# A change to a kernel

A Trainium2 kernel in Tile. Each change is traced through the code before it is run; then its result is given, and at the end why.

## The inputs

From the reference program:

~~~python
D_MODEL = 1024
BATCH = 1
SEQ = 256
DEPTH = 1
GRID_W = 64
CTX_LEN = 256
MLA_HEADS = 8
MLA_NOPE = 64
MLA_ROPE = 32
MLA_QK = MLA_NOPE + MLA_ROPE
MLA_V = 64
Q_LORA = 384
KV_LORA = 256
NA_HEADS = 8
NA_DIM = 64
NA_WIN_H = 8
NA_WIN_W = 16
MIX_WIDTH = MLA_HEADS * MLA_V + NA_HEADS * NA_DIM
Q_COLS = Q_LORA + NA_HEADS * NA_DIM
KV_COLS = KV_LORA + MLA_ROPE + 2 * NA_HEADS * NA_DIM
N_GROUPS = 4
EXPERTS_PER_GROUP = 4
N_EXPERTS = N_GROUPS * EXPERTS_PER_GROUP
TOP_K_IN_GROUP = 2
D_EXPERT = 512
Q_BLOCK = 128
ROPE_THETA = 10000.0
NORM_EPS = 1e-6
MASK_VALUE = -1e30
CHUNK = 64
D_MIX = D_MODEL
HEAD_DIM = 64
N_HEADS_A = 8
N_HEADS_B = 8
D_A = N_HEADS_A * HEAD_DIM
D_B = N_HEADS_B * HEAD_DIM
SG_BLOCK = 128
D_FF = 2816
CONV_W = 3
EPS = 1e-6
D_IN = 2 * D_A + 3 * D_B + N_HEADS_B
_drawn_inputs = setup_inputs
def setup_inputs(seed=0):
    out = dict(first_inputs(seed))
    for name, value in second_inputs(seed + 1).items():
        if name != "x":
            out[name + "_2"] = value
    return out
def setup_inputs(seed=0):
    import zlib
    import numpy as np
    out = dict(_drawn_inputs(seed))
    spreads = {}
    factors = {'b_mod': 2.728,
     'norm_attn_g': 8.0,
     'norm_ffn_g': 4.956,
     'q_a_norm_g': 8.0,
     'kv_a_norm_g': 8.0,
     'na_rel_bias': 4.467,
     'b_router_group': 8.0,
     'b_router_expert': 8.0,
     'norm_mix_g_2': 3.508,
     'sg_ln_g_2': 7.938,
     'norm_ffn_g_2': 11.191,
     'b_conv_2': 22.955,
     'norm_final_g_2': 21.554,
     'sg_b_2': 3.254}
    for name, (base, spread) in spreads.items():
        noise = np.random.default_rng([zlib.crc32(name.encode()), seed]).standard_normal(out[name].shape)
        drawn = base * np.exp(spread * noise) if base else spread * noise
        out[name] = __import__('jax').numpy.asarray(drawn.astype(out[name].dtype))
    for name, factor in factors.items():
        out[name] = (out[name] * factor).astype(out[name].dtype)
    return out
~~~

## The kernel

This version passes the check below. Parts that the changes do not touch are left out, as marked.

~~~python
# ... lines 1 to 5 stand in the diff
from concourse import mybir
F32 = mybir.dt.float32
F32R = mybir.dt.float32r
I32 = mybir.dt.int32
AF = mybir.ActivationFunctionType
OP = mybir.AluOpType
AX = mybir.AxisListType
PSUM = bass.MemoryType.PSUM
P = 128
D = 1024
KD = 8
T = 256
EPS = 1e-6
NEG = -1e30
NE = 16
CAP = 64
# ... lines 22 to 26 left out
        self.at, self.parts, self.n = {}, [], 0
# ... lines 28 to 32 left out
        self.at[name] = (self.n, self.n + a.shape[1])
# ... lines 34 to 37 left out
def _consts():
    c, ca, cz = Cols(), Cols(), Cols()
    f = np.float32
    c.add("ident", np.eye(P, dtype=f))
# ... lines 42 to 62 left out
    c.add("slot", np.broadcast_to(np.arange(CAP, dtype=f) - f(1000.0), (P, CAP)))
# ... lines 64 to 83 left out
NA_MOD = [0, 2, 4, 6, 8, 10, 12, 14]
MOD_END = 3
MOD_END1 = 1
NA_FROM = 8
MLA_MOD = []
MLA_MOE = [1, 1, 1, 1, 1, 1, 1, 1, 0, 0, 0, 0, 1, 1]
ON_POOL = (5, 7)
PRE_AT = (0, 2)
# ... lines 92 to 97 stand in the diff
DELAY_FROM = NF - 2
LASTCUT = 94
KIND = [1] * 9 + [0, 0, 1, 0, 0, 2, 2, 2, 3, 3, 4, 1]
FIRST = "m0 m1 w0 w3"
WARM = 30
EARLY = ("x0 j4 g0 x1 r0 c0 s0 h0 pA g1 j1 c1 h1 pB A0 g2 A1 c2 h2 g3 B0 B1 c3 h3 A2 B2 pC g4 C0 C1 B3 c4 g5 h4 A3 C2 A4 c5 h5 B4 C3 g6 A5 c6 g7 h6 B5 C4 l0 A6 c7 h7 "
         "B6 C5 B7 A7 C6 C7")
MANUAL = {mybir.EngineType.PE}
# ... lines 106 to 108 left out
def layout(i):
# ... lines 110 to 158 left out
    we = np.empty((NE, 6, P, 2048), np.float32)
    we[:, 0:2] = g["w_gate"][0].reshape(NE, 2, 4, P, 512).transpose(0, 1, 3, 2, 4).reshape(NE, 2, P, 2048)
    we[:, 2:4] = g["w_up"][0].reshape(NE, 2, 4, P, 512).transpose(0, 1, 3, 2, 4).reshape(NE, 2, P, 2048)
    we[:, 4:6] = g["w_down"][0].reshape(NE, 2, 2, P, 1024).transpose(0, 1, 3, 2, 4).reshape(NE, 2, P, 2048)
    out["wE"] = we
# ... lines 164 to 179 left out
    out["gfin"] = np.ascontiguousarray(g["norm_final_g_2"].reshape(1, D))
    return out
def build(tc, xT, cT, consts, constsA, constsZ, vec, wmod, wA, relb, wE, wC, sgw, sgb, sgln, gfin, out, dbg=None):
# ... lines 183 to 185 left out
    mm = nc.tensor.matmul
# ... lines 187 to 190 left out
    with ExitStack() as top:
        def pool(st, name, bufs=1, side="left", **kw):
# ... lines 193 to 199 left out
        psp = top.enter_context(tc.tile_pool(name="psp", bufs=8, space=PSUM))
        top.enter_context(tc.manual_schedule(engines=MANUAL))
        X = cp.tile([P, KD, T], F32, name="X")
# ... lines 203 to 206 left out
        nc.sync.dma_start(X, xT)
        nc.gpsimd.dma_start(C[:, :ccut], consts[:, :ccut])
        ones = cp.tile([P, P], F32, name="ones")
        nc.vector.memset(ones, 1.0)
# ... lines 211 to 216 left out
        nc.scalar.activation(junk, eps, AF.Silu)
# ... lines 218 to 223 left out
        ident = cst("ident")
# ... lines 225 to 228 left out
        def bank():
            return psp.tile([P, 512], F32, name=nm_("b"), tag="b")
        order_only = mybir.DependencyInfo(mybir.DependencyClass.NoSync, mybir.DependencyReason.DATA)
        complete = mybir.DependencyInfo(mybir.DependencyClass.Sync, mybir.DependencyReason.DATA)
        last = [None]
        after = [None]
# ... lines 235 to 237 left out
        def queue(d):
            if last[0] is not None:
                tc.add_manual_dep(d.ins, last[0].ins.name, order_only, reason="loads in order")
            last[0] = d
# ... lines 242 to 244 left out
        def load(src, n=2048, pl=None, cuts=1):
            t = (pl or rawp).tile([P, 2048], F32, name=nm_("raw"), tag="raw")
# ... lines 247 to 253 left out
        def halves(raw, n=2048, slots=None, step=1024, on=None):
            out = []
            for a in range(0, n, step):
# ... lines 257 to 261 left out
                else:
                    hl = slots.tile([P, 2048], F32R, name=nm_("whl"), tag="raw")
                h, l = hl[:, :1024], hl[:, 1024:]
                hc = nc.scalar.copy(h[:, : b - a], raw[:, a:b])
                after[0] = (on or nc.vector).tensor_sub(l[:, : b - a], raw[:, a:b], h[:, : b - a])
                if lowdep:
                    follow(after[0], lowdep[1])
                    if a:
                        follow(hc, lowdep[0])
                if hold:
# ... lines 272 to 274 left out
                    follow(hc, g[0])
# ... lines 276 to 285 left out
        def moe_chunk(i):
            p, r = divmod(i, 12)
            return wE[2 * p + r % 2, r // 2]
# ... lines 289 to 294 left out
        def rstd_cols(sums, n, col):
            nb = sums.shape[-1] // P
            pc = bank()
            for b in range(nb):
                mm(pc[:, b:b + 1], sums[:, b * P:(b + 1) * P], ones[:, 0:1], start=True, stop=True)
            return nc.scalar.activation(col, pc[:, :nb], AF.Sqrt, bias=eps, scale=1.0 / n), nc.vector.reciprocal(col, col)
        def spread(col):
            nb = col.shape[-1]
            pb = bank()
            for b in range(nb):
                mm(pb[:, b * P:(b + 1) * P], col[:, b:b + 1].to_broadcast([P, P]), ident, start=True, stop=True)
            return pb
        sr = ExitStack()
        with ExitStack() as sa:
            ap = pool(sa, "ap")
            big = pool(sr, "big", bufs=BIG, side="right")
            def bigt(shape, name, dt=F32):
                n = int(np.prod(shape[1:]))
                t = big.tile([P, 2048], dt, name=name, tag="raw")
                t = t[:shape[0], :n]
                if len(shape) == 3:
                    return t.rearrange("p (a b) -> p a b", a=shape[1])
                if len(shape) == 4:
                    return t.rearrange("p (a b c) -> p a b c", a=shape[1], b=shape[2])
                return t
            mod2 = cp.tile([P, 32], F32, name="mod2")
# ... lines 321 to 328 left out
            def mod_mm(i, raw):
                hf, k = divmod(i, KD)
                if k == 0:
                    pmod[hf] = bank()
                for j in range(4):
                    mm(pmod[hf][32 * j:32 * j + 32], sil[:, k], raw[:, j * 512:(j + 1) * 512], start=k == 0, stop=k == KD - 1)
# ... lines 335 to 338 left out
            def mod_end(hf):
                while due and due[0][0] < KD * (hf + 1):
                    mod_mm(*due.pop(0))
                rows = ar.tile([P, 512], F32, name=f"rm{hf}", tag="rm", bufs=1)
                nc.vector.tensor_copy(rows, pmod[hf])
                return lambda: mod_cols(hf, rows)
            def mod_cols(hf, rows):
                pt = bank()
                for i in range(4):
                    nc.tensor.transpose(pt[:, i * P:(i + 1) * P], rows[:, i * P:(i + 1) * P], ident)
                src = pt.rearrange("p (i j w) -> p j i w", i=4, w=32)[:, :, :, 0]
                o = hf * 16
                nc.vector.tensor_add(mod2[:, o:o + 16].rearrange("p (j i) -> p j i", i=4), src,
                                     vv("b_mod")[:, 16 + o:32 + o].rearrange("p (j i) -> p j i", i=4))
            oH, oL = pairhl("o")
            with ExitStack() as sp:
                pp = pool(sp, "pp")
                pr = pool(sp, "pr", bufs=2)
                CX = bigt([P, KD, T], "CX")
# ... lines 358 to 364 left out
                silu = nc.scalar.activation(sil[:, :, 0:2], vv("cond").rearrange("p (k r) -> p k r", r=2), AF.Silu)
                pj = bank()
                for k in range(WARM):
                    mm(pj[:, :P], ones, ones, start=True, stop=True)
                sqs_, d = [], silu
                for i, src in enumerate((X, CX)):
                    sq = bigt([P, KD, T], f"sq{i}")
# ... lines 372 to 384 left out
                def sums(i):
                    for b in range(2):
                        for k in range(1 + i):
                            mm(pcol[:, 2 * i + b:2 * i + b + 1], sqs_[i][:, k, b * P:(b + 1) * P], ones[:, 0:1],
                               start=i + b == 0, stop=i + b + k == 3)
                def busy(n):
                    for _ in range(n):
                        mm(pj[:, :T], ones, X[:, 0], start=True, stop=True)
                r1 = pp.tile([P, 768], F32, name="r1", tag="rows3")[:, :512]
                rs_ = [r1]
                def spread_r1(_):
                    rs_[0] = spread(col)
                def rest(_):
# ... lines 398 to 400 left out
                def rstd_first(_):
                    nc.scalar.activation(col, pcol[:, 0:4], AF.Sqrt, bias=eps, scale=1.0 / D)
                    nc.vector.reciprocal(col, col)
                hHt = [bigt([P, 4, 512], f"hH{i}", F32R) for i in range(2)]
                hLt = [bigt([P, 4, 512], f"hL{i}", F32R) for i in range(2)]
# ... lines 406 to 412 left out
                def gemv(c):
                    raw = mraw[c] if c in mraw else load(wmod[c])
                    pms[c] = bank()
                    for k in range(KD):
                        j = 32 * (k % 4)
                        mm(pms[c][j:j + 32, 0:256], sil[:, k], raw[:, k * 256:(k + 1) * 256], start=k < 4, stop=k >= 4)
                def cols(c):
# ... lines 420 to 427 left out
                    nc.vector.tensor_scalar(G[:, c, 2:4], pc[:, 2:4], bs[:, c:c + 1], gA[:, c:c + 1], op0=OP.add, op1=OP.mult)
                def operand(c):
                    d = pr.tile([P, 512], F32, name=f"d{c}", tag="d", bufs=2)
                    r = rs_[0] if c < 2 else r1
                    nc.vector.tensor_mul(d[:, :T], X[:, c], r[:, :T])
                    nc.vector.tensor_mul(d[:, T:], CX[:, c], r[:, T:])
                    acts.append(nc.scalar.activation(d[:, :T], d[:, :T], AF.Identity, scale=G[:, c, 2:3], bias=G[:, c, 0:1]))
                    nc.vector.tensor_scalar(d[:, T:], d[:, T:], G[:, c, 3:4], G[:, c, 1:2], op0=OP.mult, op1=OP.add)
# ... lines 436 to 439 left out
                def ready_w(group):
                    c = {"A": 0, "B": 3, "C": 4}[group]
                    raw = wraw[c] if c in wraw else load(wA[c])
                    lowdep[:] = ops[len(ops) - 1]
                    early[group] = [(hl, bank()) for hl in halves(raw, slots=None if c == 0 else big)]
# ... lines 445 to 498 left out
                for c, g in enumerate("BC"):
                    for j, (hl, ps) in enumerate(early[g]):
                        for hh in range(2):
                            h = 2 * (2 * c + j) + hh
                            own, other = slice(64 * hh, 64 * hh + 64), slice(64 - 64 * hh, 128 - 64 * hh)
# ... lines 504 to 525 left out
                for i, bt in enumerate((bigt([P, 2048], "bias"), bigt([P, 1024], "biasL"))):
                    n = (32, 16)[i]
                    bw = bt.rearrange("p (r c) -> p r c", c=64)
                    for r in range(2):
                        src = bass.AP(relb.tensor, offset=(4 * i + 1 - r) * 8 * BW + 63, ap=[[56 * BW - 1, 64], [BW, n], [1, 64]])
                        d = nc.gpsimd.dma_start(bw[64 * r:64 * r + 64], src)
                        tc.add_manual_dep(d.ins, ops[KD - 1][0].ins.name, complete, reason="behind the first weights")
                    nc.vector.tensor_add(bw, bw, cstA("win").unsqueeze(1).to_broadcast([P, n, 64]))
                    bias.append(bt.rearrange("p (r h c) -> p r h c", h=8, c=64))
                pv = [bank() for _ in range(4)]
                for c in range(4):
# ... lines 537 to 542 left out
                    for kk in range(2):
                        k = 2 * c + kk
                        s = slice(kk * 512, (kk + 1) * 512)
                        for b in range(4):
                            tb = slice(b * P, (b + 1) * P)
# ... lines 548 to 550 left out
                for c in range(2):
                    for j, hl in enumerate(split(wA[5 + c])):
                        ps = proj(hl, 0, T)
                        for hh in range(2):
                            rw = slice(64 * hh, 64 * hh + 64)
                            other = slice(64 - 64 * hh, 128 - 64 * hh)
                            h = 2 * (2 * c + j) + hh
                            for to in (rw, other):
                                nc.scalar.activation(NQH[to, h], ps[rw, :T], AF.Copy, scale=0.125)
                                nc.vector.scalar_tensor_tensor(NQL[to, h], ps[rw, :T], 0.125, NQH[rw, h], op0=OP.mult, op1=OP.subtract)
# ... lines 561 to 564 left out
            KM = [bigt([96, 4, 512], f"KM{i}") for i in range(2)]
            VM = bigt([P, 4, 512], "VM")
            QM = bigt([96, 8, T], "QM")
            for km in KM:
                nc.vector.tensor_copy(km[64:96], kr[0:32].unsqueeze(1).to_broadcast([32, 4, 512]))
            lexp = [None]
            def softmax(ps, n):
                nm = ar.tile([P, 1], F32, name=nm_("nm"), tag="nm", bufs=3)
                nc.vector.tensor_reduce(nm, ps, axis=AX.X, op=OP.max, negate=True)
                rs = ar.tile([P, 1], F32, name=nm_("rs"), tag="rs", bufs=3)
                pt = ar.tile([P, 512], F32, name=nm_("P"), tag="P", bufs=LEAD + 1)
                lexp[0] = nc.scalar.activation(pt[:, :n], ps, AF.Exp, bias=nm, accum_out=rs)
                nc.vector.reciprocal(rs, rs)
                after[0] = nc.vector.tensor_scalar(pt[:, :n], pt[:, :n], rs, None, op0=OP.mult)
                return pt
            class Unit:
                def __init__(self, pair, na, b, hh, group):
                    self.pair, self.na, self.b, self.hh, self.group = pair, na, b, hh, group
                def scores(self):
                    pair, b, hh = self.pair, self.b, self.hh
                    h = 2 * pair + hh
                    tb = slice(b * P, (b + 1) * P)
# ... lines 587 to 600 left out
                def turn(self):
                    pt = bank()
                    for kb in range(4):
                        nc.tensor.transpose(pt[:, kb * P:(kb + 1) * P], self.p[:, kb * P:(kb + 1) * P], ident)
                    self.pS = ar.tile([P, 512], F32, name=nm_("pS"), tag="pS", bufs=4)
                    nc.scalar.copy(self.pS, pt)
            def values(ua, ub):
                pair, b, na = ua.pair, ua.b, ua.na
                tb = slice(b * P, (b + 1) * P)
# ... lines 610 to 648 left out
            def ukv_v(b):
                ps = bank()
                tb = slice(b * P, (b + 1) * P)
# ... lines 652 to 656 left out
            def uq(g):
                ws_ = halves(load(wA[10 + g], 1152), 1152, step=768)
                for b in range(2):
                    pqs[b, g] = bank()
                    tb = slice(b * P, (b + 1) * P)
# ... lines 662 to 667 left out
            def uq_rope(b, g):
                cb = cs[:, b:b + 1].to_broadcast([P, 4, 16])
                sb_ = sn[:, b:b + 1].to_broadcast([P, 4, 16])
# ... lines 671 to 682 left out
            def uq_turn(b, g):
                pt = bank()
                for j in range(4):
                    nc.tensor.transpose(pt[:96, j * P:(j + 1) * P], qts[b, g][:, j], ident)
# ... lines 687 to 715 left out
            bigB = [None]
# ... lines 717 to 719 left out
            def moe_next():
# ... lines 721 to 726 left out
                pl, tag = {1: (big, "raw"), 2: (bigB[-1], "raw"), 3: (wp, "w"), 4: (ho, "tL")}[kind]
                t = pl.tile([P, 2048], F32, name=nm_("raw"), tag=tag)
# ... lines 729 to 735 left out
            def w_out_tile(c0, ks, m, then=None):
                if m % 4 == 0 and c0 + m // 4 not in ws:
                    ws[c0 + m // 4] = halves(w_raw[c0 + m // 4])
                h, l = ws[c0 + m // 4][(m % 4) // 2]
                ps = bank()
                for i, k in enumerate(ks):
                    s = slice((m % 2) * 512 + i * P, (m % 2) * 512 + (i + 1) * P)
                    mm3(ps[:, :T], (h[:, s], l[:, s]), (oH[:, k], oL[:, k]), i == 0, i == 3)
                nc.vector.scalar_tensor_tensor(X[:, m], ps[:, :T], mod2[:, m:m + 1], X[:, m], op0=OP.mult, op1=OP.add)
            def mla_every(i):
                if i in MLA_MOD:
                    mod_step(NA_FROM + len(NA_MOD) + MLA_MOD.index(i))
                for _ in range(MLA_MOE[i] if i < len(MLA_MOE) else 0):
# ... lines 749 to 758 left out
        bigB.append(pool(sb, "bigB", bufs=3))
        mix = bigt([P, 2048], "mix")
# ... lines 761 to 764 left out
        nc.vector.scalar_tensor_tensor(G2, mod2[:, 16:24], 1.0, vv("norm_ffn_g"), op0=OP.add, op1=OP.mult)
        ws[14], ws[15] = halves(w_raw[14]), halves(w_raw[15], slots=bigB[-1])
        wr = vv("w_router").rearrange("p (k n) -> p k n", n=20)
        wrG = sgt[:, 0:160].rearrange("p (k n) -> p k n", n=20)
        nc.vector.tensor_mul(wrG, wr, G2.unsqueeze(2).to_broadcast([P, KD, 20]))
        wrS = sgt[:, 160:320].rearrange("p (k n) -> p k n", n=20)
        nc.vector.tensor_mul(wrS, wr, mod2[:, 8:16].unsqueeze(2).to_broadcast([P, KD, 20]))
        lg0 = bp.tile([P, 20], F32, name="lg0")
        nc.vector.tensor_reduce(lg0, wrS.rearrange("p k n -> p n k"), axis=AX.X, op=OP.add)
        lgs = [bank(), bank()]
        tks = {}
        acc2 = mix[:, 0:T]
        sqs = [mix[:, T:2 * T], mix[:, 2 * T:3 * T]]
        def tile_end(m):
            for b in range(2):
                xb = X[:, m, b * P:(b + 1) * P]
                mm(lgs[b][:, 0:20], xb, wrG[:, m], start=m == 0, stop=m == KD - 1)
        for m in range(8):
# ... lines 783 to 785 left out
            if m == 0:
                nc.scalar.activation(acc2, X[:, m], AF.Square)
            else:
                sq = sqs[m % 2]
                nc.scalar.activation(sq, X[:, m], AF.Square)
                if m < 7:
                    nc.gpsimd.tensor_add(acc2, acc2, sq)
        tile_end(KD - 1)
        for b in range(2):
            mm(lgs[b][:, 32:33], acc2[:, b * P:(b + 1) * P], ones[:, 0:1], start=True, stop=False)
            mm(lgs[b][:, 32:33], sq[:, b * P:(b + 1) * P], ones[:, 0:1], start=False, stop=True)
        pl0 = bank()
        mm(pl0[:, 0:20], ones, lg0, start=True, stop=True)
        nc.vector.tensor_add(lg0, pl0[:, 0:20], vv("b_router"))
        for g in range(2):
            for b in range(2):
                tks[g, b] = bank()
                for k in range(4):
                    nc.tensor.transpose(tks[g, b][:, k * P:(k + 1) * P], X[:, 4 * g + k, b * P:(b + 1) * P], ident)
        ready.extend(moe_next() for _ in range(len(KIND) - moe_q[0]))
        dump("x1", X)
        with sb:
            def small(shape, name, dt=F32):
                return bp.tile([P] + shape, dt, name=name)
            def bc(ap_, n):
                return ap_.unsqueeze(len(ap_.shape)).to_broadcast(list(ap_.shape) + [n])
            col = small([2], "colB")
            for b in range(2):
                sq_ = nc.scalar.activation(col[:, b:b + 1], lgs[b][:, 32:33], AF.Sqrt, bias=eps, scale=1.0 / D)
# ... lines 815 to 817 left out
            for b in range(2):
                nc.vector.scalar_tensor_tensor(L[:, b].rearrange("p g j -> p (g j)"), lgs[b][:, 0:20], col[:, b:b + 1], lg0, op0=OP.mult, op1=OP.add)
# ... lines 820 to 823 left out
            nc.vector.tensor_reduce(mx_, L, axis=AX.X, op=OP.max)
            nc.vector.tensor_sub(L, L, bc(mx_, 4))
            lexp[0] = nc.scalar.activation(ex, L, AF.Exp)
            hT = ho.tile([P, 2, D], F32, name="hT", tag="tH")
            for g in range(2):
                for b in range(2):
                    follow(nc.scalar.activation(hT[:, b, g * 512:(g + 1) * 512], tks[g, b], AF.Copy, scale=col[:, b:b + 1]), lexp[0])
            e1 = small([2, 5, 4], "e1")
            nc.vector.scalar_tensor_tensor(e1, L, 0.0, prio, op0=OP.is_ge, op1=OP.mult)
            nc.vector.tensor_reduce(mx_, e1, axis=AX.X, op=OP.max)
# ... lines 834 to 836 left out
            nc.vector.scalar_tensor_tensor(d2, oh, NEG, L, op0=OP.mult, op1=OP.add)
            mx2 = small([2, 5], "mx2")
            nc.vector.tensor_reduce(mx2, d2, axis=AX.X, op=OP.max)
            nc.vector.tensor_tensor(e1, d2, bc(mx2, 4), op=OP.is_equal)
            nc.vector.tensor_mul(e1, e1, prio)
            nc.vector.tensor_reduce(mx2, e1, axis=AX.X, op=OP.max)
            nc.vector.tensor_tensor(e1, e1, bc(mx2, 4), op=OP.is_equal)
            nc.vector.tensor_add(e1, e1, oh)
            goh = oh[:, :, 0, :]
            top, exe = e1[:, :, 1:5], ex[:, :, 1:5]
            sel = small([2, 4, 4], "sel")
            nc.vector.tensor_mul(sel, top, bc(goh, 4))
# ... lines 849 to 854 stand in the diff
            nc.vector.scalar_tensor_tensor(place, sel, -1000.0, rk[:, 0:32].rearrange("p (b n) -> p b n", b=2), op0=OP.mult, op1=OP.add)
            slot = cst("slot")
            SS = {}
            def slots_of(p):
                SS[p] = mix[:, 1536 + p % 2 * 256:1792 + p % 2 * 256].rearrange("p (b e s) -> p b e s", b=2, e=2)
                for b in range(2):
                    nc.vector.tensor_tensor(SS[p][:, b], bc(place[:, b, 2 * p:2 * p + 2], CAP),
                                            slot.unsqueeze(1).to_broadcast([P, 2, CAP]), op=OP.is_equal)
                SS[p] = SS[p].rearrange("p b e s -> p b (e s)")
# ... lines 864 to 867 left out
            nc.vector.tensor_reduce(den[:, :, 1:5], comb, axis=AX.X, op=OP.add)
            nc.vector.tensor_reduce(den[:, :, 0:1], ex[:, :, 0:1], axis=AX.X, op=OP.add)
# ... lines 870 to 872 left out
            nc.vector.tensor_mul(cw, cw, den[:, :, 0:1].to_broadcast([P, 2, 4]))
            nc.vector.tensor_mul(comb, comb, bc(cw, 4))
            comb = comb.rearrange("p b g j -> p b (g j)")
            def late_routing():
                rk2 = bank()
                mm(rk2[:, 0:16], ones, sel[:, 0], start=True, stop=False)
                mm(rk2[:, 0:16], ones, sel[:, 1], start=False, stop=True)
                most = small([1], "most")
                nc.vector.tensor_reduce(most, rk2[:, 0:16], axis=AX.X, op=OP.max)
                nc.vector.tensor_copy(mosti, most)
                over = d2.rearrange("p b g j -> p (b g j)")[:, :32].rearrange("p (b n) -> p b n", b=2)
                nc.vector.scalar_tensor_tensor(over, place, float(CAP) - 1000.0, comb, op0=OP.is_ge, op1=OP.mult)
                ovT = sgt[:16, :T]
                ot = bank()
                for b in range(2):
                    nc.tensor.transpose(ot[:16, b * P:(b + 1) * P], over[:, b], ident)
                nc.vector.tensor_copy(ovT, ot[:16, :T])
                nc.gpsimd.dma_start(ovD, ovT)
                dump("comb", comb)
            mosti = small([1], "mosti", I32)
            ovD = tc.dram_tile([16, T], F32, name="ovD")
            pend = None
            def combine(yH, yL, ST, then=None):
                for m in range(KD):
# ... lines 897 to 901 left out
                    if m % 2 == 1:
                        for mi in (m - 1, m):
                            e = nc.vector.scalar_tensor_tensor(X[:, mi], ps[:, (mi % 2) * T:(mi % 2 + 1) * T], mod2[:, 24 + mi:25 + mi], X[:, mi],
                                                               op0=OP.mult, op1=OP.add)
# ... lines 906 to 909 left out
            def freed(*ends):
                used.extend(ends)
                for _ in ends:
                    if moe_q[0] < 12 * 8:
                        ready.append(moe_next())
            YY = bigt([P, 2, D], "YY", F32R)
            yH, yL = YY[:, 0], YY[:, 1]
            def affine(dst, src, k, on_vector):
                if on_vector:
                    nc.vector.tensor_scalar(dst, src, G2[:, k:k + 1], mod2[:, 8 + k:9 + k], op0=OP.mult, op1=OP.add)
                else:
                    nc.scalar.activation(dst, src, AF.Identity, scale=G2[:, k:k + 1], bias=mod2[:, 8 + k:9 + k])
            def gather(p):
                for g in range(2):
                    ps = bank()
                    for k in range(4):
                        for b in range(2):
                            d = (4 * g + k) * P
# ... lines 928 to 937 stand in the diff
                            s = slice(kk * 512, (kk + 1) * 512)
                            la = mm(ps[0:64], XE[:, k, 0:64], wa[:, s], start=k == 0, stop=k == KD - 1)
                            lb = mm(ps[64:128], XE[:, k, 64:128], wb[:, s], start=k == 0, stop=k == KD - 1)
                        freed(la, lb)
# ... lines 942 to 948 stand in the diff
                for b in range(2):
                    mm(aux[:, 256:272], SS[p][:, b], comb[:, b], start=b == 0, stop=b == 1)
                ST = br.tile([P, T], F32R, name=f"ST{p}", tag="ST")
                nc.vector.tensor_copy(ST, aux[:, :T])
                wt = br.tile([P, 1], F32, name=f"wt{p}", tag="wt")
                nc.vector.tensor_copy(wt[0:64], aux[0:64, 256 + 2 * p:257 + 2 * p])
                nc.vector.tensor_copy(wt[64:128], aux[64:128, 257 + 2 * p:258 + 2 * p])
# ... lines 956 to 962 stand in the diff
                nc.scalar.activation(sg, pg, AF.Silu)
                hd = sgt.rearrange("p (f t) -> p f t", f=4)
                for hf in range(2):
                    o = slice(hf * 256, hf * 256 + 256)
                    nc.vector.scalar_tensor_tensor(sg[:, o], sg[:, o], wt, pu[:, o], op0=OP.mult, op1=OP.mult)
                for hf in range(2):
                    o = slice(hf * 256, hf * 256 + 256)
                    pt = bank()[:, :256]
                    for i in range(2):
                        nc.tensor.transpose(pt[:, i * P:(i + 1) * P], hd[:, 2 * hf + i], ident)
# ... lines 973 to 977 left out
                for hf in range(2):
                    wa, wb = next_pair()
                    for ff in range(2):
                        f = 2 * hf + ff
                        for n in range(2):
                            s = slice(ff * D + n * 512, ff * D + (n + 1) * 512)
                            la = mm(pd[n][0:64], hd[:, f, 0:64], wa[:, s], start=f == 0, stop=f == 3)
                            lb = mm(pd[n][64:128], hd[:, f, 64:128], wb[:, s], start=f == 0, stop=f == 3)
                    freed(la, lb)
                for n in range(2):
                    o = slice(n * 512, (n + 1) * 512)
                    ylast = (nc.scalar.copy(yH[:, o], pd[n]), nc.vector.tensor_sub(yL[:, o], pd[n], yH[:, o]))
# ... lines 990 to 1035 stand in the diff
            hlast = list(ylast)
            def pre_high(i):
                hl = wp.tile([P, 2048], F32R, name=nm_("w"), tag="w")
                pre.append((hl[:, :1024], hl[:, 1024:]))
                return nc.scalar.copy(pre[i][0], raw0[:, i * 1024:(i + 1) * 1024])
            def pre_low(i, on):
                return on.tensor_sub(pre[i][1], raw0[:, i * 1024:(i + 1) * 1024], pre[i][0])
            def operands(k, e):
                if k in PRE_AT:
                    follow(pre_high(PRE_AT.index(k)), hlast[0])
                follow(e, hlast[1])
                hlast[0] = nc.scalar.activation(hH[:, k], X[:, k], AF.Copy, scale=gFM[:, k:k + 1])
# ... lines 1048 to 1057 left out
            for k in range(KD):
                if k in ON_POOL:
                    xg = sqs[ON_POOL.index(k) % 2]
                    nc.gpsimd.tensor_mul(xg, X[:, k], gFM[:, k:k + 1].to_broadcast([P, T]))
                    nc.gpsimd.tensor_sub(hL[:, k], xg, hH[:, k])
                else:
                    d = nc.vector.scalar_tensor_tensor(hL[:, k], X[:, k], gFM[:, k:k + 1], hH[:, k], op0=OP.mult, op1=OP.subtract)
# ... lines 1065 to 1068 left out
        dump("x2", X)
        sr.close()
        with ExitStack() as sc:
# ... lines 1072 to 1077 left out
            cr = pool(mst, "cr1", bufs=2)
# ... lines 1079 to 1085 left out
            def proj2_pair(wa, wb, lag):
                ps = [bank(), bank()]
                for _, i, k in sorted([(k, 0, k) for k in range(KD)] + [(k + lag, 1, k) for k in range(KD)]):
                    h, l = (wa, wb)[i]
                    s = slice(k * P, (k + 1) * P)
# ... lines 1091 to 1098 left out
            def proj2(hl):
                ps = bank()
                h, l = hl
                for k in range(KD):
                    s = slice(k * P, (k + 1) * P)
                    mm3(ps[:, :T], (h[:, s], l[:, s]), (hH[:, k], hL[:, k]), k == 0, k == KD - 1)
                return ps
            def tokproj(c0, meanwhile={}):
                pw = [bank(), bank()]
                for c in range(2):
                    ch = csplit(c0 + c)
                    for kk in range(4):
                        k = 4 * c + kk
                        h, l = ch[kk // 2]
                        s = slice((kk % 2) * 512, (kk % 2 + 1) * 512)
                        for b in range(2):
                            tb = slice(b * P, (b + 1) * P)
# ... lines 1116 to 1120 left out
            nc.gpsimd.dma_start(lnr, sgln[0:1].to_broadcast([P, 512]))
            sbr = mx.tile([P, 4, P], F32, name="sbr")
            sbv = sgb.rearrange("(j two) t -> two j t", two=2)
            for r in range(2):
                nc.gpsimd.dma_start(sbr[64 * r:64 * r + 64], sbv[r:r + 1].to_broadcast([64, 4, P]))
# ... lines 1126 to 1140 left out
            acc2 = mx.tile([P, 2, T], F32, name="acc2z")
            def squares(k):
                sq = acc2 if k == 0 else dec.rearrange("p a b -> p (a b)")[:, (k % 6) * 512:(k % 6 + 1) * 512].rearrange("p (a b) -> p a b", a=2)
                nc.scalar.activation(sq[:, 0], X[:, k], AF.Square)
                nc.scalar.activation(sq[:, 1], X[:, k], AF.Square, scale=gF[:, k:k + 1])
                if k:
                    nc.vector.tensor_add(acc2, acc2, sq)
# ... lines 1148 to 1154 left out
            for k in range(KD):
                s = slice(k * 8, (k + 1) * 8)
# ... lines 1157 to 1161 left out
            def norms():
                pc = bank()
                for i in range(2):
                    for b in range(2):
                        mm(pc[:, 2 * i + b:2 * i + b + 1], acc2[:, i, b * P:(b + 1) * P], ones[:, 0:1], start=True, stop=True)
                nc.vector.tensor_scalar(r1c, pc[:, 0:2], 1.0 / D, EPS, op0=OP.mult, op1=OP.add)
                nc.vector.tensor_scalar(rzc, pc[:, 2:4], 1.0 / D, None, op0=OP.mult)
                nc.vector.scalar_tensor_tensor(rzc, r1c, EPS, rzc, op0=OP.mult, op1=OP.add)
                nc.scalar.activation(rc, rc, AF.Sqrt)
                nc.vector.reciprocal(rc, rc)
            def norms_spread():
# ... lines 1173 to 1175 left out
                for j in range(4):
                    nc.vector.scalar_tensor_tensor(q[:, j], pqs[j][:, :T], 0.125, rz, op0=OP.mult, op1=OP.mult)
# ... lines 1178 to 1182 left out
            nc.vector.scalar_tensor_tensor(ab, fl, -1.0, fl, op0=OP.mult, op1=OP.max)
            nc.scalar.activation(ab, ab, AF.Exp, scale=-1.0)
            nc.scalar.activation(ab, ab, AF.Ln, bias=ones[0:8, 0:1])
# ... lines 1186 to 1196 left out
            def decay_turn():
                pt = bank()
                for b in range(2):
                    nc.tensor.transpose(pt[:, b * 8:(b + 1) * 8], ls[:, b * P:(b + 1) * P], ident[:8, :8])
# ... lines 1201 to 1213 left out
            def decay(h):
                pb = bank()
                for i in range(2):
                    mm(pb[:, i * T:(i + 1) * T], pick[:, h + i:h + i + 1].to_broadcast([40, P]), cs, start=True, stop=True)
# ... lines 1218 to 1222 left out
                nc.gpsimd.tensor_add(dv, dv, causal.unsqueeze(1).unsqueeze(1).to_broadcast([P, 2, 2, P]))
# ... lines 1224 to 1229 left out
            def gate_tok(pw):
# ... lines 1231 to 1234 left out
                nc.vector.tensor_reduce(st, va, axis=AX.X, op=OP.add)
                nc.vector.tensor_scalar(st, st, -1.0 / 64, None, op0=OP.mult)
# ... lines 1237 to 1240 left out
                nc.vector.tensor_reduce(sv, vs, axis=AX.X, op=OP.add)
# ... lines 1242 to 1244 left out
                nc.gpsimd.tensor_mul(va.rearrange("p (b g) d -> p b (g d)", b=2), va.rearrange("p (b g) d -> p b (g d)", b=2),
                                     lnr.unsqueeze(1).to_broadcast([P, 2, 512]))
# ... lines 1247 to 1257 left out
            def scores(j):
                rs = cr.tile([P, 2, 2], F32, name=nm_("rs"), tag="rs", bufs=4)
                nm = cr.tile([P, 2, 2], F32, name=nm_("nm"), tag="nm", bufs=4)
                pr = prs[j] = cr.tile([P, 2, 384], F32, name=nm_("sc"), tag="sc", bufs=4)
                pss_ = [bank(), bank()]
                for b in range(2):
                    for hh in range(2):
                        rw = slice(64 * hh, 64 * hh + 64)
# ... lines 1266 to 1268 left out
                for b in range(2):
                    v = pr[:, :, b * P:b * P + (b + 1) * P]
                    nc.vector.tensor_reduce(nm[:, b], v, axis=AX.X, op=OP.max, negate=True)
# ... lines 1272 to 1275 left out
            def turn_p(j):
                pts[j] = []
                for hh in range(2):
                    pT = bank()
                    for i in range(3):
                        nc.tensor.transpose(pT[:, i * P:(i + 1) * P], prs[j][:, hh, i * P:(i + 1) * P], ident)
                    pS = cr.tile([P, 384], F32, name=nm_("pSc"), tag="pS", bufs=4)
                    lastp[0] = nc.scalar.copy(pS, pT[:, :384])
                    pts[j].append(pS)
            def values_p(j):
                po = bank()
                for i in range(3):
                    for hh in range(2):
                        h = 2 * j + hh
                        rw = slice(64 * hh, 64 * hh + 64)
# ... lines 1291 to 1301 left out
            def gating(j):
# ... lines 1303 to 1307 left out
                ga = cr.tile([P, T], F32, name=f"ga{j}", tag="ga")
                nc.vector.tensor_add(ga.rearrange("p (b t) -> p b t", b=2), ps[:, :T].rearrange("p (b t) -> p b t", b=2),
                                     sbr[:, j:j + 1].to_broadcast([P, 2, P]))
# ... lines 1311 to 1325 left out
            pss = [bank() for _ in range(4)]
            def w_out_part(i, part):
                h, l = wt[i]
                for k in range(4 * part, 4 * part + 4):
                    s = slice(k * P, (k + 1) * P)
# ... lines 1331 to 1336 left out
            for k in range(KD):
                nc.vector.scalar_tensor_tensor(X[:, k], X[:, k], gF[:, k:k + 1], r1, op0=OP.mult, op1=OP.mult)
            dump("y1", X)
# ... lines 1340 to 1342 left out
            for c in range(0, 4, 2):
                if c:
                    wt = csplit(10 + c) + csplit(11 + c)
                    pss = [bank() for _ in range(4)]
                for i in range(4):
# ... lines 1348 to 1351 left out
                    nc.vector.tensor_add(X[:, m], X[:, m], pss[i][:, :T])
                    flast = (nc.scalar.activation(fH[:, m], X[:, m], AF.Copy, scale=gN[:, m:m + 1]),
                             nc.vector.scalar_tensor_tensor(fL[:, m], X[:, m], gN[:, m:m + 1], fH[:, m], op0=OP.mult, op1=OP.subtract))
                    slast = square_sum(sums, m, X[:, m], cr, "sqs")
                    if m == 4:
                        hold[:] = [flast]
            dump("x3", X)
            colD = cp.tile([P, 2], F32, name="colD")
            yo = [[bank(), bank()] for _ in range(2)]
            for k in range(KD):
                for b in range(2):
                    mm(yo[b][k // 4][:, (k % 4) * P:(k % 4 + 1) * P], X[:, k, b * P:(b + 1) * P], ident, start=k % 4 == 0, stop=False)
            pc = bank()
            for b in range(2):
                mm(pc[:, b:b + 1], sums[:, b * P:(b + 1) * P], ones[:, 0:1], start=True, stop=True)
            sq_ = nc.scalar.activation(colD, pc[:, 0:2], AF.Sqrt, bias=eps, scale=1.0 / D)
            nc.vector.reciprocal(colD, colD)
            warm(AF.Silu, sq_)
            mst.close()
            cc = pool(sc, "c2")
            cr = pool(sc, "cr2", bufs=2)
# ... lines 1373 to 1376 left out
            gfr = cc.tile([P, D], F32, name="gfr")
            nc.gpsimd.dma_start(gfr, gfin[0:1].to_broadcast([P, D]))
# ... lines 1379 to 1404 left out
            wd = [None]
# ... lines 1406 to 1461 left out
~~~

## The check

Each version is built for the chip and then run in the instruction-level simulator with its race detector on. The run must end, and the outputs must be finite and agree with the reference within bounds. A version can fail by a data race, a semaphore race, a deadlock, NaN or inf, wrong values, a read of memory that it has not written, or a refusal by the build. The simulator fills memory that was never written with NaN and refuses most reads of bytes that still belong to an earlier tile. Tile gives a tile its slot at its first write; tiles of one tag take their slots in the order in which the code first writes them, while other ready work may be reordered; a deadlock over slots is found when the kernel is built. The race detector takes semaphore waits and drains, with what follows from them, as order. Queue order serves between TensorE's matmuls and transposes, except in the row-tile case below; on another engine it does not order a compute instruction's write after an earlier compute instruction's read, whatever the distance. It also counts as data races, when nothing orders them, two engines on one PSUM bank and 32-partition quadrant, reads included; two matmuls from different row tiles of one tiling mode into one bank and quadrant; and two Pool instructions in which different Q7 cores both read or both write the same 16 partitions, the cores being counted from each operand's start partition. A wait on an engine's compute instruction covers its earlier compute instructions. Most reads of SBUF or PSUM bytes last written under another tensor's name are refused, padding included.

## Change 1, to the kernel above

~~~diff
--- before.py
+++ after.py
@@ -1,5 +1,6 @@
 import math
 from contextlib import ExitStack
+import itertools
 import numpy as np
 import concourse.bass as bass
 import concourse.tile as tile
@@ -92,6 +93,7 @@
 PRE_LAG = 2
 DECAY_AT = ['', '', 't', 'c', '', 'd0', 'd4', '']
 WARM_Z = 8
+WARM_R = 4
 NORM_AT = (0, 2)
 ATTEND = ['d2 s0 g1 g0 s1', 'd6 g2 g3', 's2', 's3', '', '', '', '']
 LAG = 2
@@ -849,6 +851,8 @@
             self_ = sel.rearrange("p b g j -> p (b g j)")
             sel = sel.rearrange("p b g j -> p b (g j)")
             rk = bank()
+            for k in range(WARM_R):
+                mm(rk[:, 0:T], ones, acc2, start=True, stop=True)
             mm(rk[:, 0:32], cst("before"), self_, start=True, stop=False)
             mm(rk[:, 16:32], ones, sel[:, 0], start=False, stop=True)
             place = small([2, 16], "place")
@@ -928,10 +932,53 @@
                             mm(ps[:, k * P:(k + 1) * P], hT[:, b, d:d + P], SS[p][:, b], start=b == 0, stop=b == 1)
                     for k in range(4):
                         affine(XE[:, 4 * g + k], ps[:, k * P:(k + 1) * P], 4 * g + k, k % 2)
+            def overflow():
+                last[0] = None
+                with tc.If(n_most > CAP):
+                    ob, turns = [bank() for _ in range(4)], itertools.count()
+                    spare = [bigB[-1].tile([P, 2048], F32, name=f"spare{c}", tag="raw") for c in range(3)]
+                    H2f, fw = spare[0].rearrange("p (k t) -> p k t", k=KD), spare[1:]
+                    for k in range(KD):
+                        ps = ob[next(turns) % 4]
+                        for b in range(2):
+                            nc.tensor.transpose(ps[:, b * P:(b + 1) * P], hT[:, b, k * P:(k + 1) * P], ident)
+                        affine(H2f[:, k], ps[:, :T], k, False)
+                    hc = bigt([P, 5, T], "hc")
+                    hid, cr = hc[:, 0:4], hc[:, 4]
+                    with tc.For_i(0, NE, 1) as e:
+                        nc.gpsimd.dma_start(cr, ovD[bass.ds(e, 1)].to_broadcast([P, T]))
+                        def dload(c):
+                            t = fw[c % 2]
+                            nc.sync.dma_start(t, wE[bass.ds(e, 1), c].rearrange("o p n -> p (o n)"))
+                            return t
+                        wg = [dload(0), dload(1)]
+                        for f in range(4):
+                            pg = ob[next(turns) % 4]
+                            for k in range(KD):
+                                s = slice((k % 4) * 512 + f * P, (k % 4) * 512 + (f + 1) * P)
+                                mm(pg[:, :T], wg[k // 4][:, s], H2f[:, k], start=k == 0, stop=k == KD - 1)
+                            nc.scalar.activation(hid[:, f], pg[:, :T], AF.Silu)
+                        wu = [dload(2), dload(3)]
+                        for f in range(4):
+                            pu = ob[next(turns) % 4]
+                            for k in range(KD):
+                                s = slice((k % 4) * 512 + f * P, (k % 4) * 512 + (f + 1) * P)
+                                mm(pu[:, :T], wu[k // 4][:, s], H2f[:, k], start=k == 0, stop=k == KD - 1)
+                            nc.vector.tensor_mul(hid[:, f], hid[:, f], pu[:, :T])
+                            nc.vector.tensor_mul(hid[:, f], hid[:, f], cr)
+                        wd = [dload(4), dload(5)]
+                        for m in range(KD):
+                            ps = ob[next(turns) % 4]
+                            for f in range(4):
+                                s = slice((f % 2) * D + m * P, (f % 2) * D + (m + 1) * P)
+                                mm(ps[:, :T], wd[f // 2][:, s], hid[:, f], start=f == 0, stop=f == 3)
+                            nc.vector.scalar_tensor_tensor(X[:, m], ps[:, :T], mod2[:, 24 + m:25 + m], X[:, m], op0=OP.mult, op1=OP.add)
             gather(0)
             for p in range(8):
-                def pairmm(ps, c0):
+                def pairmm(ps, between=None):
                     for hf in range(2):
+                        if hf and between:
+                            between()
                         wa, wb = next_pair()
                         for kk in range(4):
                             k = 4 * hf + kk
@@ -942,7 +989,7 @@
                 if p == 1:
                     late_routing()
                 pg = bank()
-                pairmm(pg, 0)
+                pairmm(pg, overflow if p == 7 else None)
                 aux = bank()
                 for b in range(2):
                     nc.tensor.transpose(aux[:, b * P:(b + 1) * P], SS[p][:, b], ident)
@@ -956,7 +1003,7 @@
                 pu = bank()
                 if p == 7:
                     combine(*pend)
-                pairmm(pu, 2)
+                pairmm(pu)
                 if 0 < p < 7:
                     combine(*pend)
                 sg = sgt
@@ -990,46 +1037,6 @@
                 pend = (yH, yL, ST)
                 if p == 2:
                     n_most = nc.values_load(mosti[0:1, 0:1], min_val=0, max_val=T)
-                if p == 6:
-                    last[0] = None
-                    with tc.If(n_most > CAP):
-                        spare = [bigB[-1].tile([P, 2048], F32, name=f"spare{c}", tag="raw") for c in range(3)]
-                        H2f, fw = spare[0].rearrange("p (k t) -> p k t", k=KD), spare[1:]
-                        for k in range(KD):
-                            ps = bank()
-                            for b in range(2):
-                                nc.tensor.transpose(ps[:, b * P:(b + 1) * P], hT[:, b, k * P:(k + 1) * P], ident)
-                            affine(H2f[:, k], ps[:, :T], k, False)
-                        hc = bigt([P, 5, T], "hc")
-                        hid, cr = hc[:, 0:4], hc[:, 4]
-                        with tc.For_i(0, NE, 1) as e:
-                            nc.gpsimd.dma_start(cr, ovD[bass.ds(e, 1)].to_broadcast([P, T]))
-                            def dload(c):
-                                t = fw[c % 2]
-                                nc.sync.dma_start(t, wE[bass.ds(e, 1), c].rearrange("o p n -> p (o n)"))
-                                return t
-                            wg = [dload(0), dload(1)]
-                            for f in range(4):
-                                pg = bank()
-                                for k in range(KD):
-                                    s = slice((k % 4) * 512 + f * P, (k % 4) * 512 + (f + 1) * P)
-                                    mm(pg[:, :T], wg[k // 4][:, s], H2f[:, k], start=k == 0, stop=k == KD - 1)
-                                nc.scalar.activation(hid[:, f], pg[:, :T], AF.Silu)
-                            wu = [dload(2), dload(3)]
-                            for f in range(4):
-                                pu = bank()
-                                for k in range(KD):
-                                    s = slice((k % 4) * 512 + f * P, (k % 4) * 512 + (f + 1) * P)
-                                    mm(pu[:, :T], wu[k // 4][:, s], H2f[:, k], start=k == 0, stop=k == KD - 1)
-                                nc.vector.tensor_mul(hid[:, f], hid[:, f], pu[:, :T])
-                                nc.vector.tensor_mul(hid[:, f], hid[:, f], cr)
-                            wd = [dload(4), dload(5)]
-                            for m in range(KD):
-                                ps = bank()
-                                for f in range(4):
-                                    s = slice((f % 2) * D + m * P, (f % 2) * D + (m + 1) * P)
-                                    mm(ps[:, :T], wd[f // 2][:, s], hid[:, f], start=f == 0, stop=f == 3)
-                                nc.vector.scalar_tensor_tensor(X[:, m], ps[:, :T], mod2[:, 24 + m:25 + m], X[:, m], op0=OP.mult, op1=OP.add)
             hH, hL = pairhl("z")
             pre = []
             raw0 = load(wC[0], cuts=2)
~~~

### Trace

1. The diff, hunk by hunk.
- Hunk 1 imports `itertools`.
- Hunk 2 adds the constant `WARM_R = 4`.
- Hunk 3 adds four matmuls `mm(rk[:, 0:T], ones, acc2, start=True, stop=True)` into PSUM tile `rk` (tag "b"), reading `acc2 = mix[:, 0:T]`.
- Hunk 4 defines `overflow()`, the old `If` block. It now uses four fixed banks `ob` in rotation instead of a new `bank()` per group. It takes three "raw" tiles from `bigB[-1]` (bufs=3) and one "raw" tile `hc` from `big`. `pairmm` gains `between`, called at `hf == 1`.
- Hunk 5 passes `overflow` to the gate `pairmm` at `p == 7`.
- Hunk 6 drops an unused argument.
- Hunk 7 removes the block from the end of `p == 6`.

2. Warm matmuls, operands. `ones` is [128,128] F32 in SBUF. `acc2` is [128,256] F32 in SBUF. The output is 256 fp32 columns, under the 512 of one bank. Is `acc2` written? `nc.scalar.activation(acc2, X[:, m], AF.Square)` at m == 0 writes all 256 columns under `mix`, and the Pool adds follow for m = 1 to 6. Later printed writes into `mix` include `SS[p]` at 1536 to 2047 and `sqs` at 256 to 767, outside 0 to 255. The read is legal and of written bytes.

3. Warm matmuls, written-bits. After the fourth, columns 0 to 255 of `rk` hold data with bits set. The next line, `mm(rk[:, 0:32], cst("before"), self_, start=True, stop=False)`, clears the bank's bits and overwrites 0 to 31. `mm(rk[:, 16:32], ..., start=False)` adds onto bits just set. The reader takes only `rk[:, 0:32]`. The Trainium skill, "PSUM — Partial Sum Buffer", states that matmuls start and complete in program order, and these are full 128-row matmuls of one row tile. The rank values are unchanged.

4. New position of the block. For p = 7 the sequence is `pg = bank()`, then hf 0 with `next_pair()` and k = 0 to 3 (`start=k == 0`, no stop). Then comes `overflow()`, then hf 1 with k = 4 to 7, all `start=False`. The group in `pg` is open across the `If`. Can a `start=True` inside clear its bits? The same page states that such a matmul clears only the bank holding its output. `pg` is first written at k = 0 and last read by `nc.scalar.activation(sg, pg, AF.Silu)` after the block, so it keeps its slot, and the `ob` tiles take other slots of tag "b". The bits of `pg` survive whether or not the branch runs.

5. PSUM slot count at the `If`. Tag "b" has 8 slots. The live tiles are `pg` and the four `ob`, which makes 5. The p = 6 tiles are `pg`, `aux`, `pu`, the `ps` banks of `combine`, the two `pt` and `pd[0..1]`, and all have printed readers before the block; `pd[n]` ends at the `ylast` copy and subtract. `gather` banks end at `affine`. `combine(*pend)` for p = 7 comes after, with `aux` and `pu` allocated after the block. That leaves three spare slots. Lines 864 to 867 and 990 onward are partly left out, so further long-lived banks cannot be counted.

6. Rotation of `ob`. `turns` advances as the Python code runs. The transposes take turns 0 to 7 (ob 0,1,2,3,0,1,2,3). In the loop body the gate takes 8 to 11, the up projection 12 to 15 and the down projection 16 to 23. The body has 16 turns, and every trip of e uses the same assignment. Take turn 4: the transposes into `ob[0]` follow `affine(H2f[:, 0], ps[:, :T], ...)` on ScalarE, which is a write after a read on one tile. Tile tracks that per tile and emits the wait. Turn 12 rewrites `ob[0]` after the Silu read of turn 8, and turn 8 of the next trip follows the vector read of turn 20 across the back-edge barrier. Each group opens with `start=k == 0` or `start=f == 0`, or is a transpose. Each reader takes `[:, :T]`, which its group writes in full. Each turn's bank is read by one engine, and a PE write separates a ScalarE reader from the next VectorE reader.

7. The three `spare` tiles need all three slots of `bigB[-1]`. Which chunks hold them? `KIND` has nine 1s at 0 to 8, then 9:0, 10:0, 11:1, 12:0, 13:0, 14 to 16:2, 17 and 18:3, 19:4, 20:1. Kind 2 is `bigB[-1]`, giving chunks 14, 15 and 16, which `divmod(i, 12)` places in p = 1. The kind chosen for chunks past index 20 is decided in lines 721 to 726, which are left out. What the printed lines do fix is the request count. `freed` adds one request per end, starting from 21. After p = 6, 84 chunks are consumed, and 21 + 84 exceeds 96, so the limit `moe_q[0] < 12 * 8` was reached at 75 consumed, inside p = 6. No load is added between the old and new positions. Chunks 84 and 85 are now consumed before the block, so the set of chunk tiles live across it shrinks from 84–95 to 86–95.

8. `hc` from `big`. The same count applies: two fewer chunk tiles are live. `mix` and `YY` stay live at both positions. The value of `BIG` is left out. `next_pair()` for hf 1 is called after `between()`, so it holds nothing new across the block.

9. Moved reads. `n_most` is bound at `p == 2` in the enclosing function, and `overflow` reads it at p = 7. `ovD` is written by `late_routing()` at p = 1. `hT`, `G2` and `mod2` are written earlier. The names `pg`, `pu`, `ps` and `wd` inside `overflow` are now local, so the outer `pg` bound at p = 7 is not overwritten. `wE[..., c]` with c = 0 to 5 and e = 0 to 15 fits (16, 6, P, 2048).

10. Order of updates to `X`. The block adds into `X[:, m]`. `combine` for p = 6 runs at `if p == 7: combine(*pend)`, after the block at both positions, so the sum order is the same. `XE`, read by hf 1, is not written inside the block.

11. Removed block. The waits it carried return with `overflow()`. `last[0] = None` moves with it, and step 7 shows that no `moe_next()` falls between the two positions, so no NoSync edge from those loads crosses the `If`. The per-group slot releases inside `For_i` are replaced by the tile dependencies of step 6. The PE queue now runs hf 0, the block, then hf 1. Nothing inside waits on hf 1, since its slots and inputs come from earlier work.

12. Weighing. No fault follows from the printed lines. The riskiest new access is the accumulation into `pg` resumed after the `If`. It is closed by `ob = [bank() ...]` taking distinct slots while `pg` waits for `activation(sg, pg, AF.Silu)`, with 5 of 8 banks counted. The remaining doubt is a slot deadlock in the hidden chunk placement, which step 7 shows is no tighter than before. The forecast is a pass.

Verdict before the run: it passes the check (chance of passing: 77 in 100).

### Result

The version passed the check.

## Why change 1 passed

A near version deadlocked:

~~~text
DeadlockException: Deadlock detected!
Tile b569_3652 (needed by I-3648, BassTileConditionalBlock from kernel.py::936) is waiting for a slot of tag 'b' of pool 'psp' (bufs=8); only 1 of that tag's slots is held (by b568_3639), but this control-flow block can't start until as many are free as its body uses.
If the tiles on a line above must be live at the same time, raise bufs= for their tag or give some of them another tag.
  line 1463, in kernel: with tile.TileContext(nc, **TCARGS) as tc:
~~~

From that version to this one:

~~~diff
--- before.py
+++ after.py
@@ -1,4 +1,5 @@
 import math
 from contextlib import ExitStack
+import itertools
 import numpy as np
 import concourse.bass as bass
@@ -935,8 +936,9 @@
                 last[0] = None
                 with tc.If(n_most > CAP):
+                    ob, turns = [bank() for _ in range(4)], itertools.count()
                     spare = [bigB[-1].tile([P, 2048], F32, name=f"spare{c}", tag="raw") for c in range(3)]
                     H2f, fw = spare[0].rearrange("p (k t) -> p k t", k=KD), spare[1:]
                     for k in range(KD):
-                        ps = bank()
+                        ps = ob[next(turns) % 4]
                         for b in range(2):
                             nc.tensor.transpose(ps[:, b * P:(b + 1) * P], hT[:, b, k * P:(k + 1) * P], ident)
@@ -952,5 +954,5 @@
                         wg = [dload(0), dload(1)]
                         for f in range(4):
-                            pg = bank()
+                            pg = ob[next(turns) % 4]
                             for k in range(KD):
                                 s = slice((k % 4) * 512 + f * P, (k % 4) * 512 + (f + 1) * P)
@@ -959,5 +961,5 @@
                         wu = [dload(2), dload(3)]
                         for f in range(4):
-                            pu = bank()
+                            pu = ob[next(turns) % 4]
                             for k in range(KD):
                                 s = slice((k % 4) * 512 + f * P, (k % 4) * 512 + (f + 1) * P)
@@ -967,5 +969,5 @@
                         wd = [dload(4), dload(5)]
                         for m in range(KD):
-                            ps = bank()
+                            ps = ob[next(turns) % 4]
                             for f in range(4):
                                 s = slice((f % 2) * D + m * P, (f % 2) * D + (m + 1) * P)
~~~

The change moves `with tc.If(n_most > CAP)` between the two halves of the gate `pairmm` at `p == 7`. There `pg` holds the partial sum of k = 0 to 3 and keeps its slot of tag "b" until the Silu read after the block.

The deciding rule comes from the message: a control-flow block "can't start until as many are free as its body uses". The near version called `bank()` per group inside the block, 8 + 4 + 4 + 8 = 24 tiles on `bufs=8`. One slot was held by b568_3639, likely `pg`, and the 7 free were not enough for b569_3652, likely the block's first bank. `pg` is released only after hf 1, which follows the block, so the build found the deadlock.

`ob, turns = [bank() for _ in range(4)], itertools.count()` cuts the demand to 4 tiles, so 1 + 4 = 5 of 8. `ob[next(turns) % 4]` reuses them under per-tile dependencies, and no `start=True` in the block touches the bank of `pg`.

The starting kernel also called `bank()` per group. Its block stood at the end of `p == 6`, where no printed bank was still waiting for a later reader. On the chip this version is not run.

The trace in hindsight. One clause of step 5 is false: the two `pt` tiles of p = 6 have no printed reader, since lines 973 to 977, which follow their transposes, are left out. Step 5 decided it: `pg` plus four `ob` is 5 of 8 slots. The message's single held slot fits that count and removes the doubt about further long-lived banks. The trace never stated the rule that the block needs its slots free before it starts, nor that 7 free slots fail with per-group `bank()`.

Steps 7, 8 and 11 rested on left-out lines: the body of `moe_next`, the kind of chunks past index 20, and `BIG`. The pass settles the "raw" slot doubt, since a slot deadlock is found at build. Whether the branch was taken in the run is not shown.

To carry over. When a `tc.If` block is moved to a point where a tile stays live across it, count for each tag the slots held by tiles that the body does not use plus the slots the body uses, and compare with `bufs`. The body's slots are at most `bufs`, however many tiles it allocates: the starting kernel's body allocated 24 on 8 and passed. For PSUM, an accumulation group left open across the block is such a held slot.
